# A change to a kernel

A Trainium2 kernel in raw Bass. Each change is traced through the code before it is run; then its result is given, and at the end why.

## The inputs

From the reference program:

~~~python
D_MODEL = 1024
BATCH = 1
SEQ = 256
DEPTH = 2
CHUNK = 64
Q_BLOCK = 128
ROPE_BASE = 10000.0
EPS = 1e-6
MLA_HEADS = 8
MLA_NOPE = 64
MLA_ROPE = 32
MLA_V = 64
MLA_Q_LORA = 256
MLA_KV_LORA = 128
FOX_HEADS = 8
FOX_DIM = 64
RET_HEADS = 4
RET_QK = 256
RET_V = 512
N_GROUPS = 4
EXPERTS_PER_GROUP = 8
N_EXPERTS = N_GROUPS * EXPERTS_PER_GROUP
TOP_K = 2
D_EXPERT = 512
MOE_BLOCK = 128
N_EVEN = (DEPTH + 1) // 2
N_ODD = DEPTH // 2
EVEN_IN = MLA_Q_LORA + MLA_KV_LORA + MLA_ROPE + 3 * FOX_HEADS * FOX_DIM + FOX_HEADS
EVEN_MIX = MLA_HEADS * MLA_V + FOX_HEADS * FOX_DIM
ODD_IN = 2 * RET_HEADS * RET_QK + 2 * RET_HEADS * RET_V
ODD_MIX = RET_HEADS * RET_V
kernel_name = 'hybrid_mla_fox_retention_hmoe'
_drawn_inputs = setup_inputs
def setup_inputs(seed: int = 0) -> dict:
    key = jax.random.key(seed)
    ks = jax.random.split(key, 24)
    nrm = lambda k, shape, fan_in: jax.random.normal(k, shape, jnp.float32) * (fan_in ** -0.5)
    gain = lambda k, shape: 1.0 + 0.02 * jax.random.normal(k, shape, jnp.float32)
    return {
        'x': jax.random.normal(ks[0], (BATCH, SEQ, D_MODEL), jnp.float32),
        'ln_mix_e': gain(ks[1], (N_EVEN, D_MODEL)),
        'w_in_e': nrm(ks[2], (N_EVEN, D_MODEL, EVEN_IN), D_MODEL),
        'ln_q_e': gain(ks[3], (N_EVEN, MLA_Q_LORA)),
        'w_uq_e': nrm(ks[4], (N_EVEN, MLA_Q_LORA, MLA_HEADS * (MLA_NOPE + MLA_ROPE)), MLA_Q_LORA),
        'ln_kv_e': gain(ks[5], (N_EVEN, MLA_KV_LORA)),
        'w_ukv_e': nrm(ks[6], (N_EVEN, MLA_KV_LORA, MLA_HEADS * (MLA_NOPE + MLA_V)), MLA_KV_LORA),
        'b_f_e': 3.0 + 0.5 * jax.random.normal(ks[7], (N_EVEN, FOX_HEADS), jnp.float32),
        'w_out_e': nrm(ks[8], (N_EVEN, EVEN_MIX, D_MODEL), EVEN_MIX),
        'ln_mix_o': gain(ks[9], (N_ODD, D_MODEL)),
        'w_in_o': nrm(ks[10], (N_ODD, D_MODEL, ODD_IN), D_MODEL),
        'w_out_o': nrm(ks[11], (N_ODD, ODD_MIX, D_MODEL), ODD_MIX),
        'ln_ffn': gain(ks[12], (DEPTH, D_MODEL)),
        'w_rg': nrm(ks[13], (DEPTH, D_MODEL, N_GROUPS), D_MODEL),
        'b_rg': 0.01 * jax.random.normal(ks[14], (DEPTH, N_GROUPS), jnp.float32),
        'w_re': nrm(ks[15], (DEPTH, D_MODEL, N_EXPERTS), D_MODEL),
        'b_re': 0.01 * jax.random.normal(ks[16], (DEPTH, N_EXPERTS), jnp.float32),
        'w_gate': nrm(ks[17], (DEPTH, N_EXPERTS, D_MODEL, D_EXPERT), D_MODEL),
        'w_up': nrm(ks[18], (DEPTH, N_EXPERTS, D_MODEL, D_EXPERT), D_MODEL),
        'w_down': nrm(ks[19], (DEPTH, N_EXPERTS, D_EXPERT, D_MODEL), D_EXPERT),
        'ln_f': gain(ks[20], (D_MODEL,)),
    }
def setup_inputs(seed=0):
    import zlib
    import numpy as np
    out = dict(_drawn_inputs(seed))
    spreads = {}
    factors = {'ln_q_e': 3.503, 'ln_f': 8.715, 'b_rg': 3.245, 'b_re': 3.544}
    for name, (base, spread) in spreads.items():
        noise = np.random.default_rng([zlib.crc32(name.encode()), seed]).standard_normal(out[name].shape)
        drawn = base * np.exp(spread * noise) if base else spread * noise
        out[name] = __import__('jax').numpy.asarray(drawn.astype(out[name].dtype))
    for name, factor in factors.items():
        out[name] = (out[name] * factor).astype(out[name].dtype)
    return out
~~~

## The kernel

This version passes the check below. Parts that the changes do not touch are left out, as marked.

~~~python
import concourse.bass as bass
from concourse import mybir
from contextlib import ExitStack
import numpy as np
F32 = mybir.dt.float32
F32R = mybir.dt.float32r
I32 = mybir.dt.int32
ACT = mybir.ActivationFunctionType
ALU = mybir.AluOpType
AX = mybir.AxisListType
P = 128
SEQ = 256
TC = SEQ // P
D = 1024
DC = D // P
EPS = 1e-6
Q_LORA, KV_LORA, ROPE, NOPE, VD = 256, 128, 32, 64, 64
HEADS = 8
QK = NOPE + ROPE
# ... lines 20 to 23 left out
RH, RQK, RV = 4, 256, 512
GROUPS, PER, EXPERTS, DE = 4, 8, 32, 512
NR = GROUPS + EXPERTS
SLOTS = 32
ROUNDS = SEQ // SLOTS
RING = 12
UNIT = 4096
EVEN_UNITS, ODD_UNITS = 7, 16
BODY_UNITS = 3 * PER
DEEP = 4
BIG = 1e30
SEG = ((0, 0, 128), (1, 128, 256))
# ... lines 36 to 42 stand in the diff
NFIXED = CONSTS["mla"][0]
NODD = 512 + RH * 384
class Steps:
    def __init__(self, names):
        self.names, self.next = list(names), 0
    def done(self, name):
        assert self.names[self.next] == name, (name, self.names[self.next])
        self.next += 1
        return 1
    def at(self, name):
        return self.names.index(name) + 1
def tables():
    c = np.zeros((P, NCONST), np.float32)
    def put(name, a):
        lo, hi = CONSTS[name]
        c[:, lo:hi] = a
# ... lines 59 to 69 left out
    a16 = phase(ROPE // 2).reshape(TC, P, 16).transpose(1, 0, 2).reshape(P, 32)
    put("cos", np.cos(a16))
    put("sin", np.sin(a16))
# ... lines 73 to 79 stand in the diff
    o[:, 0:256], o[:, 256:512] = np.cos(aT), np.sin(aT)
    for h in range(RH):
        g = np.log(1.0 - 2.0 ** (-5.0 - h))
# ... lines 83 to 87 left out
def build(nc, x_in, w_in_e, ln_q_e, w_uq_e, ln_kv_e, w_ukv_e, w_out_e,
          w_out_o, w_gate, w_up, w_down, ln_f, gains_turned, w_router, b_small, units_o, consts, consts_odd, out):
    ctx = ExitStack()
    with ctx:
        def sb(name, shape, dt=F32):
            return ctx.enter_context(nc.sbuf_tensor(name, shape, dt))
        def sem(name):
            return ctx.enter_context(nc.semaphore(name))
        base = (nc.sbuf_base + 31) // 32 * 32
        AT_A = RING * UNIT
# ... lines 98 to 105 stand in the diff
            return nc.alloc_sbuf_tensor_at(name, shape, dt, offset=base + 4 * floats)[tuple(slice(None) for _ in shape)]
# ... lines 107 to 113 stand in the diff
            def __init__(self, base):
                self.base, self.used = base, 0
            def __call__(self, n, pattern=None, **dims):
# ... lines 117 to 120 left out
        part = [at(s * UNIT, f"slot{s}_parts", [P, UNIT], F32R) for s in range(RING)]
# ... lines 122 to 147 left out
        raw = at(2 * UNIT, "residual_turned", [P, DC, SEQ])
# ... lines 149 to 153 left out
        yl = at(4 * UNIT + 3072, "y_low", [P, 4, SEQ], F32R)
        yh_last = at(AT_A, "y_high_last", [P, 4, SEQ], F32R)
# ... lines 156 to 161 stand in the diff
        gsel = at(AT_XN + 1536, "gsel", [P, TC, PER, SLOTS])
        act_g = at(AT_A + 2048, "act_g", [P, P])
        hid = at(AT_A + 2176, "hid", [P, P])
# ... lines 165 to 169 left out
        place = at(AT_A + 3840, "place", [P, TC, EXPERTS])
# ... lines 171 to 175 left out
        cut = Cut(small)
        wr = cut(2 * DC * NR, "p (l c n) -> p l c n", l=2, c=DC)
        small_vectors = cut(2 * NR + HEADS)
        br = small_vectors[:, 0:2 * NR].rearrange("p (l n) -> p l n", l=2)
# ... lines 180 to 182 left out
        all_ones = ones.broadcast_to([P, P])
        ss = cut(2)
        eps = cut(1)
        ms = cut(2)
        warm = cut(12)
        std = cut(2)
        rstd = cut(2)
# ... lines 190 to 192 left out
        pair_exp = cut(TC * GROUPS, "p (c g) -> p c g", c=TC)
        best1 = cut(TC * GROUPS, "p (c g) -> p c g", c=TC)
        best2 = cut(TC * GROUPS, "p (c g) -> p c g", c=TC)
# ... lines 196 to 211 stand in the diff
        gmax, first, sg4, p1 = (rt[:, 2 * k:2 * k + 2] for k in range(4))
        mc, more = rt[:, 12:13], rt[0:1, 13:14]
# ... lines 214 to 226 left out
        wk = [ctx.enter_context(nc.psum_tensor(f"wk{i}", [P, 512], F32)) for i in range(4)]
# ... lines 228 to 244 left out
        pe_s = sem("pe_steps")
        act_s = sem("act_steps")
        dve_s = sem("dve_steps")
        pool_s = sem("pool_steps")
# ... lines 249 to 262 left out
        O = {n: sem(f"o_{n}") for n in ("qT_done", "kT_done", "v_done", "sT_done", "sg_done", "y_done", "yT_done",
                                        "sq_done", "std_done",
                                        "ms_done", "rs_done", "ra_done", "yh_done", "out0", "out1", "out2", "out3")}
        def norm_steps(e):
            chunks = range(TC)
# ... lines 268 to 276 stand in the diff
                return {"act": act + ["fin:half1"], "dve": [f"fin:{s}" for s in ("u1", "u0", "r0", "xn0", "r1", "xn1")]}
            if e == "mix1":
                return {"dve": [f"{e}:xl{j}" for j in range(DC)] + [f"{e}:rs"],
                        "act": [f"{e}:xh{j}" for j in range(DC)] + [f"{e}:sq{b}" for b in range(4)] + [f"{e}:std"]}
            drains = [[f"{e}:xT{b}" for b in range(k, 4, 2)] for k in range(2)]
            return {"act": drains[0] + ["exh0", "exh1", "mix0:sa0", "mix0:sa1", "mix0:std"],
                    "dve": drains[1] + ["exl0", "exl1", "mix0:rs"], "pe": transposed}
        N = {e: norm_steps(e) for e in ("mix0", "ffn0", "mix1", "ffn1", "fin")}
        ATT_FILL = {0: ["KF1"], 2: ["VF0"], 3: ["CU"], 4: ["CT", "VF1"], 11: ["U0"]}
        att_pe = ["S0", "S1"]
        for a in range(16):
# ... lines 288 to 294 stand in the diff
                                      "QT0", "QT1", "QT2", "QT3"] + att_pe + [f"OUT0:{b}" for b in range(4)]
                   + router_pe(0) + router_pe(1))
# ... lines 297 to 301 left out
        A = Steps(N["mix0"]["act"] + ["Z0", "Z1", "sq4", "std4", "CQ", "kpe", "zabs", "zexp", "zln",
                                      "QA0", "QB0", "QA1", "QB1", "KN0", "KN2", "VM0", "QT0", "QT2"]
                  + att_act + N["ffn0"]["act"] + router_act(0) + N["mix1"]["act"] + N["ffn1"]["act"] + router_act(1)
                  + N["fin"]["act"])
# ... lines 306 to 310 left out
        att_dve += ["oh7", "o7"]
        V = Steps(N["mix0"]["dve"] + ["RR", "zlog", "ms4", "cqn", "kpe", "CK", "QF0", "QF1", "logf",
# ... lines 313 to 319 stand in the diff
            return ring[s].rearrange("p (c n) -> p c n", c=4)
        z_w = ring[0][:, 0:DC * ZC].rearrange("p (c n) -> p c n", c=DC)
# ... lines 322 to 458 left out
        def _(pool):
# ... lines 460 to 468 left out
            pool.dma_start(small_vectors, bcast(b_small[0:1, :], 2 * NR + HEADS)).then_inc(small_in, 16)
            pool.dma_start(wr.rearrange("p l c n -> p (l c n)"), w_router).then_inc(router_in, 16)
            for a in range(16):
# ... lines 472 to 476 left out
                last.then_inc(pool_s, G.done(f"n{a}"))
            links = [0]
            def link(ins):
                links[0] += 1
                ins.then_inc(chain_p, 1)
                pool.wait_ge(chain_p, links[0])
            def gating(l):
# ... lines 484 to 491 left out
                tt(gates.rearrange("p c (g j) -> p c g j", g=GROUPS), best[:, 0], best[:, 1], ALU.add
                   ).then_inc(pool_s, G.done(f"gates{l}"))
            def sum_squares(e, name, v):
                for b in range(1, 4):
                    pool.wait_ge(act_s, A.at(f"{e}:sq{b}"))
# ... lines 497 to 506 stand in the diff
            ident = C("ident")
            def project(dst, lhs, rhs, n=DC, first=True, last_one=True):
# ... lines 509 to 511 left out
            def tok(c):
                return slice(c * P, (c + 1) * P)
            def split_project(dst, stat, mov, split=None, pieces=2, n=DC, first=True, last_one=True, passed=None):
                for k in range(n):
# ... lines 516 to 519 left out
                    ins = nc.tensor.matmul(dst, sh, mh, start=(k == 0 and first), stop=False, skip_group_check=True)
                    if passed and k == 0:
                        ins.then_inc(odd_used, 1)
                    nc.tensor.matmul(dst, sh, ml, start=False, stop=False, skip_group_check=True)
                    last = nc.tensor.matmul(dst, sl, mh, start=False, stop=(k == n - 1 and last_one),
                                            skip_group_check=True)
# ... lines 526 to 530 left out
            def sums_of_squares(bank, squares):
                for c in range(TC):
                    last = nc.tensor.matmul(bank[:, c:c + 1], squares[:, 0, tok(c)], ones, start=True, stop=True)
                return last
# ... lines 535 to 688 left out
            def value_rows(c, quarters):
                hi, lo = (shaped(part[s_], UNIT, DC) for s_ in even_parts(3))
                for k in range(2 * quarters[0], 2 * quarters[-1] + 2):
                    if k % 2 == 0:
                        even_half(3)(k // 2)
                    for n, (st, mv) in enumerate(((exh, hi), (exh, lo), (exl, hi))):
                        last = nc.tensor.matmul(acc[2 if c == 0 else 0][:, :], st[:, k, tok(c)], mv[:, k, :],
                                                start=(k == 0 and n == 0), stop=(k == DC - 1 and n == 2),
                                                skip_group_check=True)
# ... lines 698 to 711 left out
                    nc.tensor.matmul(cu[:, 0:8], C("tri"), logf[:, 0, :], start=True, stop=True)
                    nc.tensor.matmul(cu[:, 8:16], C("tri"), logf[:, 1, :], start=True, stop=False)
# ... lines 714 to 761 left out
            for a in range(16):
                beside(a)
                pe.wait_ge(pool_s, G.at(f"n{a}"))
# ... lines 765 to 780 left out
            for b in range(4):
                even_out(1, b, 3).then_inc(pe_s, PE.done(f"OUT0:{b}"))
            def experts(l):
# ... lines 784 to 810 stand in the diff
                                last = nc.tensor.matmul(acc[2 * c + half][:, i * P:(i + 1) * P],
                                                        raw[:, 4 * half + i, tok(c)], ident, is_transpose=True,
                                                        start=(i == 0), stop=False, skip_group_check=True)
                    last.then_inc(pe_s, PE.done("raw"))
                def keep_running(bank, n, cols):
                    for _ in range(n):
# ... lines 817 to 833 stand in the diff
                nr = pe.value_load(rounds[0:1, l:l + 1], min_val=1, max_val=ROUNDS)
                with pe.Fori(0, nr) as r:
                    for i in range(GROUPS):
                        it = r * GROUPS + i
# ... lines 838 to 840 left out
                        def combine(quad, experts_=4, chunks=range(TC)):
                            pe.wait_ge(m["y_copied"], (it * PER + 4 * quad) * 2 + (1 + 2 * experts_))
                            pe.wait_ge(m["g_copied"], it * 2 + (quad + 2))
# ... lines 844 to 864 left out
                        def combine_last():
                            pe.wait_ge(m["y_copied"], (it * PER + PER) * 2 + 1)
                            pe.wait_ge(m["g_last_copied"], r + 1)
                            if l == 0:
                                for i in range(2):
                                    for b in range(4):
                                        rows = slice(32 * b, 32 * b + 32)
                                        last = nc.tensor.matmul(turned_total[2 * b + i], y_last[rows, i * P:(i + 1) * P],
                                                                g_last[rows, :], start=False, stop=False,
                                                                skip_group_check=True)
                                        if i:
                                            last.then_inc(m[f"bank{b}"], 1)
# ... lines 877 to 879 left out
                            for turn in range(2):
                                if turn:
                                    pe.wait_ge(m["last_half_combined"], r * 4 + 4)
                                for c in range(TC):
                                    for j in ((c + turn) % 2, (c + turn) % 2 + 2):
                                        rows = slice(32 * j, 32 * j + 32)
                                        last = nc.tensor.matmul(
                                            acc[2 * c + j // 2][:, (j % 2) * 256:(j % 2 + 1) * 256], g_last[rows, tok(c)],
                                            y_last[rows, :], start=False, stop=False, skip_group_check=True)
                                        if turn == 0:
# ... lines 890 to 900 stand in the diff
                                    for k in range(4):
                                        for c in range(TC):
# ... lines 903 to 908 left out
                            def up_or_gate(part):
                                here(3 * e + part)
                                w_ = wide(moe_slot(l, i * BODY_UNITS + 3 * e + part))
                                for k in range(DC):
                                    if part == 0 and e % 4 == 0 and k % 4 == 0:
                                        pe.wait_ge(m[f"xg_copied{k // 4}"], it * 2 + (quad + 1))
# ... lines 915 to 920 left out
                            if e % 4 == 0:
                                pe.wait_ge(m["gsel_ready"], it + 1)
# ... lines 923 to 1063 left out
        def _(act):
# ... lines 1065 to 1078 left out
            def root(e, c, rest=None):
                act.wait_ge(act_s, A.at(f"{e}:sa{c}"))
                nc.scalar.activation(std[:, c:c + 1], ss[:, c:c + 1], ACT.Sqrt, scale=1.0 / D,
                                     bias=eps[:, 0:1] if rest is None else rest[:, c:c + 1]
                                     ).then_inc(act_s, A.done(f"{e}:std{c}"))
# ... lines 1084 to 1096 left out
            def high(u_slot, h_slot, n, first, done, pieces=2, which=None):
                for i in range(pieces) if which is None else (which,):
# ... lines 1099 to 1101 left out
                    nc.scalar.activation(part[h_slot][:, cols], ring[u_slot][:, cols], ACT.Copy).then_inc(done, 1)
# ... lines 1103 to 1113 left out
            for c in range(TC):
                act.wait_ge(x_in_sem[c], 16)
                root_mean("mix0", c, xn[:, c, :])
            act.wait_ge(act_s, A.at("mix0:sa1"))
# ... lines 1118 to 1124 stand in the diff
            for c in range(TC):
                act.wait_ge(pe_s, PE.at(f"Z{c}"))
                nc.scalar.activation(zc[:, c, :], wk[c][:, 0:ZC], ACT.Copy, scale=rstd[:, c:c + 1]
# ... lines 1128 to 1135 left out
            nc.scalar.activation(r4, s4, ACT.Sqrt).then_inc(act_s, A.done("std4"))
# ... lines 1137 to 1142 left out
            nc.scalar.activation(k96T[64:96, :, :], wk[1][64:96, None, SEQ:2 * SEQ].broadcast_to([32, HEADS, SEQ]),
                                 ACT.Copy).then_inc(act_s, A.done("kpe"))
            nc.scalar.activation(zabs, zlog, ACT.Abs).then_inc(act_s, A.done("zabs"))
            act.wait_ge(act_s, A.at("zabs"))
            nc.scalar.activation(zexp, zabs, ACT.Exp, scale=-1.0).then_inc(act_s, A.done("zexp"))
            act.wait_ge(act_s, A.at("zexp"))
            nc.scalar.activation(zabs, zexp, ACT.Ln, bias=ones[:, 0:1]).then_inc(act_s, A.done("zln"))
            preload(ACT.Exp)
            banks = {"QA0": 0, "QB0": 2, "QA1": 1, "QB1": 3}
            for c in range(TC):
                for i, name in enumerate(("QA", "QB")):
                    act.wait_ge(pe_s, PE.at(f"{name}{c}"))
                    nc.scalar.activation(q_tok[:, c, i * 384:(i + 1) * 384], wk[banks[f"{name}{c}"]][:, 0:384], ACT.Copy,
                                         scale=QK ** -0.5).then_inc(act_s, A.done(f"{name}{c}"))
# ... lines 1157 to 1174 left out
            def weights(a):
                act.wait_ge(dve_s, V.at(f"m{a}"))
                for c, lo, n in SEG:
                    last = nc.scalar.activation(prob[:, a % DEEP, lo:lo + n], prob[:, a % DEEP, lo:lo + n], ACT.Exp,
                                                bias=nmx[:, a % DEEP, c:c + 1], accum_out=sm[:, a % DEEP, c:c + 1])
# ... lines 1180 to 1184 left out
            for a in range(16):
                if a == 3:
                    act.wait_ge(pe_s, PE.at("VF0"))
                    nc.scalar.activation(vf[:, 0, :], acc[2], ACT.Copy, scale=rstd[:, 0:1]).then_inc(act_s, A.done("VF0"))
# ... lines 1189 to 1203 left out
            def experts(l, arrived):
                m = M[l]
                e_ = f"ffn{l}"
                for b in range(4):
# ... lines 1208 to 1221 stand in the diff
                                         wk[bank][:, :].rearrange("p (a k) -> p a k", k=DC), ACT.Copy,
                                         scale=rstd[:, c:c + 1]).then_inc(act_s, A.done(f"{e_}:xs{n}"))
# ... lines 1224 to 1233 left out
                with act.Fori(0, nr) as r:
                    for i in range(GROUPS):
                        it = r * GROUPS + i
                        for e in range(PER):
                            n_ = it * PER + e
                            if e % 4 == 0:
                                act.wait_ge(m["gath_ready"], it * 4 + (e // 2 + 1))
# ... lines 1241 to 1251 left out
                            if e % 4 == 0:
                                act.wait_ge(m["combined"], it * 2 + (e // 4 + 1))
# ... lines 1254 to 1293 left out
            def values(hp):
                for c in range(TC):
                    b, d = got(f"v{c}", hp)
                    act.wait_ge(dve_s, V.at("mix1:rs"))
                    ins = nc.scalar.activation(vr[:, c, :], b[:, :], ACT.Copy, scale=row_r2[:, c:c + 1])
# ... lines 1299 to 1354 left out
            _, summed = experts(1, lambda b: act.wait_ge(O[f"out{b}"], RH))
            def arrived(c):
                summed(c)
                if c:
                    act.wait_ge(dve_s, V.at("fin:u1"))
# ... lines 1360 to 1364 left out
        def _(dve):
# ... lines 1366 to 1370 left out
            tt, ts, stt = nc.vector.tensor_tensor, nc.vector.tensor_scalar, nc.vector.scalar_tensor_tensor
# ... lines 1372 to 1468 left out
            def drain_o(pair):
                dve.wait_ge(pe_s, PE.at(f"O{pair}"))
                bank = wk[3][:, 0:SEQ]
# ... lines 1472 to 1478 left out
            def logits(a):
# ... lines 1480 to 1484 left out
                if a < 8:
                    ins = tt(pr, sc[:, 0:384], masks[:, 0:384], ALU.add)
                else:
                    for c, lo, n in SEG:
                        ins = stt(pr[:, lo:lo + n], sc[:, lo:lo + n], cum[:, c, a - 8:a - 7],
                                  masks[:, 384 + lo:384 + lo + n], ALU.add, ALU.add)
                ins.then_inc(dve_s, V.done(f"s{a}"))
                dve.wait_ge(dve_s, V.at(f"s{a}"))
                for c, lo, n in SEG:
                    ins = nc.vector.reduce_max(mx[:, a % DEEP, c:c + 1], pr[:, lo:lo + n], AX.X)
# ... lines 1495 to 1502 left out
            for a in range(16):
# ... lines 1504 to 1515 left out
                if a == 5:
                    dve.wait_ge(pe_s, PE.at("VF1"))
                    ts(vf[:, 1, :], acc[0], rstd[:, 1:2], None, ALU.mult).then_inc(dve_s, V.done("VF1"))
                if a >= 3 and a % 2:
                    drain_o((a - 3) // 2)
                if a < 14:
                    logits(a + 2)
                    if 3 <= a < 11:
# ... lines 1524 to 1549 stand in the diff
                nc.vector.reduce_max(gmax, gl, AX.X)
                link(nc.vector.reduce_max(best1, ea, AX.X))
                tt(oh4, gl, wide_of(gmax, GROUPS), ALU.is_equal)
# ... lines 1553 to 1559 left out
                tt(t4, gl, wide_of(gmax, GROUPS), ALU.subtract).then_inc(dve_s, V.done(f"gd{l}"))
# ... lines 1561 to 1569 left out
                dve.wait_ge(pe_s, PE.at(f"ct{l}"))
                link(nc.vector.reduce_max(mc, wk[3][:, 0:32], AX.X))
                link(ts(rt[0:1, 14:14 + ROUNDS - 1], C("more", 1), mc[0:1, :], None, ALU.is_lt))
# ... lines 1573 to 1586 stand in the diff
                link(nc.vector.reciprocal(share1, spot))
                tt(share2, pair_exp, share1, ALU.mult)
                dve.wait_ge(act_s, A.at(f"ge{l}"))
                nc.vector.reciprocal(p1, sg4).then_inc(dve_s, V.done(f"share{l}"))
                dve.wait_ge(rounds_set[l], 1)
                for n in ("hid_done", "g_copied", "y_copied"):
                    dve.sem_inc(m[n], 1)
                nr = dve.value_load(rounds[0:1, l:l + 1], min_val=1, max_val=ROUNDS)
# ... lines 1595 to 1601 stand in the diff
                            ins = tt(gsel[:, c], sel[:, c], gt, ALU.mult)
                        ins.then_inc(m["gsel_ready"], 1)
                        for e in range(PER):
                            n_ = it * PER + e
                            if e % 4 == 0:
                                dve.wait_ge(m["gath_ready"], it * 4 + (e // 2 + 2))
# ... lines 1608 to 1621 left out
                            if e % 4 == 0:
                                dve.wait_ge(m["g_ready"], it * 2 + (e // 4 + 1))
                                dve.wait_ge(m["combined"], it * 2 + (e // 4 + 1))
# ... lines 1625 to 1634 left out
                            if e == 5:
                                if i == GROUPS - 1:
                                    ts(place[:, :, :], place[:, :, :], float(SLOTS), None, ALU.subtract
                                       ).then_inc(m["place_moved"], 1)
# ... lines 1639 to 1645 stand in the diff
            def low_x(j):
                dve.wait_ge(act_s, A.at(f"mix1:xh{j}"))
# ... lines 1648 to 1661 left out
            def rotate(hp):
                for j, (name, dst) in enumerate((("q", qT), ("k", kT))):
                    b, d = got(name, hp)
                    src = b[:, :].rearrange("p (m t) -> p m t", m=2)
                    tt(ra, src, cosT, ALU.mult).then_inc(O["ra_done"], 1)
                    tt(rb, src, sinT, ALU.mult).then_inc(d, 1)
                    k = odd_use(name, hp)[1]
                    dve.wait_ge(O["ra_done"], (2 * hp + j + 1))
                    dve.wait_ge(d, (k + 2))
                    tt(dst[:, 0, :], ra[:, 0, :], rb[:, 1, :], ALU.subtract)
                    tt(dst[:, 1, :], rb[:, 0, :], ra[:, 1, :], ALU.add).then_inc(O[f"{name}T_done"], 1)
                    dve.wait_ge(O[f"{name}T_done"], (hp + 1))
# ... lines 1674 to 1681 left out
            def finish(hp):
# ... lines 1683 to 1689 left out
                for c in range(TC):
# ... lines 1691 to 1694 left out
                    dve.sem_inc(O["y_done"], 1)
            def low_T(hp):
                y_ = (yh_last, yl_last) if hp == RH - 1 else (yh, yl)
                for c in range(TC):
                    b, d = got(f"T{c}", hp)
                    dve.wait_ge(O["yh_done"], (2 * hp + c + 1))
# ... lines 1701 to 1703 left out
                    dve.sem_inc(O["yT_done"], 1)
# ... lines 1705 to 1708 left out
            dve.wait_ge(act_s, A.at("mix1:std"))
            link(nc.vector.reciprocal(row_r, std))
            tt(row_r2, row_r, row_r, ALU.mult).then_inc(dve_s, V.done("mix1:rs"))
            dve.wait_ge(dve_s, V.at("mix1:rs"))
# ... lines 1713 to 1715 left out
            for h in range(RH):
# ... lines 1717 to 1719 left out
                if h < RH - 1:
# ... lines 1721 to 1727 left out
                    else:
                        decay(h + 1)
# ... lines 1730 to 1736 stand in the diff
                    summed(1)
                else:
                    dve.wait_ge(act_s, A.at("fin:sa0"))
                tt(x[:, c, :], total[:, c, :], gain_o[:, :], ALU.mult).then_inc(dve_s, V.done(f"fin:u{c}"))
            for c in range(TC):
                dve.wait_ge(act_s, A.at(f"fin:std{c}"))
                nc.vector.reciprocal(rstd[:, c:c + 1], std[:, c:c + 1]).then_inc(dve_s, V.done(f"fin:r{c}"))
                dve.wait_ge(dve_s, V.at(f"fin:r{c}"))
                cols = slice(0, 1024 if c == 0 else 512)
                ts(x[:, c, cols], x[:, c, cols], rstd[:, c:c + 1], None, ALU.mult
                   ).then_inc(dve_s, V.done(f"fin:xn{c}"))
_INS = ['x', 'w_in_e', 'ln_q_e', 'w_uq_e', 'ln_kv_e', 'w_ukv_e', 'w_out_e', 'w_out_o', 'w_gate', 'w_up',
        'w_down', 'ln_f']
def turned(inputs):
    gains = np.stack([inputs["ln_mix_e"][0], inputs["ln_ffn"][0], inputs["ln_mix_o"][0], inputs["ln_ffn"][1]])
# ... lines 1752 to 1758 stand in the diff
    vg = [[wo[:, :, 2 * RH * RQK + (RH * m + h) * RV:2 * RH * RQK + (RH * m + h + 1) * RV] for h in range(RH)]
          for m in range(2)]
# ... lines 1761 to 1776 left out
~~~

## The check

Each version is built for the chip and then run in the instruction-level simulator with its race detector on. The run must end, and the outputs must be finite and agree with the reference within bounds. A version can fail by a data race, a semaphore race, a deadlock, NaN or inf, wrong values, a read of memory that it has not written, or a refusal by the build. The simulator fills memory that was never written with NaN and refuses most reads of bytes that still belong to an earlier tile. The race detector takes semaphore waits and drains, with what follows from them, as order. Queue order serves between TensorE's matmuls and transposes, except in the row-tile case below; on another engine it does not order a compute instruction's write after an earlier compute instruction's read, whatever the distance. It also counts as data races, when nothing orders them, two engines on one PSUM bank and 32-partition quadrant, reads included; two matmuls from different row tiles of one tiling mode into one bank and quadrant; and two Pool instructions in which different Q7 cores both read or both write the same 16 partitions, the cores being counted from each operand's start partition. A wait on an engine's compute instruction covers its earlier compute instructions. Most reads of SBUF or PSUM bytes last written under another tensor's name are refused, padding included.

## Change 1, to the kernel above

~~~diff
--- before.py
+++ after.py
@@ -36,7 +36,7 @@
 CONSTS = {}
 _at = 0
 for _n, _w in (("ident", 128), ("tri", 128), ("cos", 32), ("sin", 32), ("iota", 32), ("arg4", 4), ("arg8", 8),
-               ("more", ROUNDS - 1), ("pick", 8), ("mla", 384), ("fox", 384)):
+               ("more", ROUNDS - 1), ("pick", 32), ("row4", 32), ("mla", 384), ("fox", 384)):
     CONSTS[_n] = (_at, _at + _w)
     _at += _w
 NCONST = _at
@@ -73,7 +73,8 @@
     put("iota", 1 + np.arange(SLOTS)[None, :])
     put("arg4", np.arange(GROUPS)[None, :] - GROUPS)
     put("arg8", np.arange(PER)[None, :] - PER)
-    put("pick", p[:, None] % 32 == np.arange(HEADS)[None, :])
+    put("pick", p[:, None] % 32 == np.arange(32)[None, :])
+    put("row4", np.broadcast_to(np.arange(32)[None, :] == GROUPS, (P, 32)))
     put("more", SLOTS * np.arange(1, ROUNDS)[None, :])
     o = np.zeros((P, NODD), np.float32)
     aT = phase(RQK // 2).T
@@ -98,8 +99,8 @@
         NA = 4416
         AT_XN = AT_A + NA
         AT_CONST = AT_XN + TC * D
-        AT_SMALL = AT_CONST + 384
-        whole = sb("whole", [P, AT_SMALL + 1008])
+        AT_SMALL = AT_CONST + 436
+        whole = sb("whole", [P, AT_SMALL + 936])
         pick = sb("pick", [P, HEADS], F32R)
         rounds = sb("rounds", [1, 2], I32)
         def at(floats, name, shape, dt=F32):
@@ -107,7 +108,7 @@
         ring = [at(s * UNIT, f"ring{s}", [P, UNIT]) for s in range(RING)]
         xn = at(AT_XN, "xn", [P, TC, D])
         const = at(AT_CONST, "const", [P, NFIXED])
-        small = at(AT_SMALL, "small", [P, 1008])
+        small = at(AT_SMALL, "small", [P, 936])
         def C(name, rows=P):
             return const[0:rows, CONSTS[name][0]:CONSTS[name][1]]
         class Cut:
@@ -156,6 +157,7 @@
         yl_last = at(AT_A + 1024, "y_low_last", [P, 4, SEQ], F32R)
         xnT = at(AT_XN, "xnT", [P, DC, SEQ])
         sq = at(AT_A + 2048, "squares", [P, 4, 2 * SEQ])
+        sums = at(AT_A, "router_sums", [P, 2, SEQ])
         rows = at(AT_A, "scaled_rows", [P, TC, DC, P])
         xg = at(AT_XN, "xg", [P, DC, 4 * SLOTS])
         sel = at(AT_XN + 1024, "sel", [P, TC, PER, SLOTS])
@@ -196,16 +198,13 @@
         spot = cut(TC * GROUPS, "p (c g) -> p c g", c=TC)
         share1 = cut(TC * GROUPS, "p (c g) -> p c g", c=TC)
         share2 = cut(TC * GROUPS, "p (c g) -> p c g", c=TC)
-        zlog = cut(16, "p (c h) -> p c h", c=TC)
-        zabs = cut(16, "p (c h) -> p c h", c=TC)
-        zexp = cut(16, "p (c h) -> p c h", c=TC)
-        logf = cut(16, "p (c h) -> p c h", c=TC)
-        cum = cut(16, "p (c h) -> p c h", c=TC)
+        forget = cut(80)
+        zlog, zabs, zexp, logf, cum = (forget[:, 16 * i:16 * i + 16].rearrange("p (c h) -> p c h", c=TC) for i in range(5))
+        lg = forget[:, 0:2 * NR].rearrange("p (c n) -> p c n", c=TC)
         mx = cut(2 * DEEP, "p (b c) -> p b c", b=DEEP)
         nmx = cut(2 * DEEP, "p (b c) -> p b c", b=DEEP)
         sm = cut(2 * DEEP, "p (b c) -> p b c", b=DEEP)
         rsm = cut(2 * DEEP, "p (b c) -> p b c", b=DEEP)
-        lg = cut(2 * NR, "p (c n) -> p c n", c=TC)
         oh4 = cut(8, "p (c n) -> p c n", c=TC)
         t4 = cut(8, "p (c n) -> p c n", c=TC)
         rt = cut(22)
@@ -268,9 +267,9 @@
             transposed = [f"{e}:xT{i}" for i in range(4)]
             if e in ("ffn0", "ffn1"):
                 copies = (lambda b: [f"{e}:raw{b}"]) if e == "ffn1" else (lambda b: [])
-                return {"dve": [f"{e}:xn{b}" for b in range(4)] + [f"{e}:rs", f"{e}:lg"],
+                return {"dve": [f"{e}:xn{b}" for b in range(4)] + [f"{e}:sums", f"{e}:rs", f"{e}:lg"],
                         "act": sum([[f"{e}:sq{b}"] + copies(b) for b in range(4)], [])
-                        + [f"{e}:std"] + [f"{e}:xs{n}" for n in range(4)]}
+                        + [f"{e}:sums", f"{e}:std"] + [f"{e}:xs{n}" for n in range(4)]}
             act = sum([[f"{e}:sa{c}", f"{e}:std{c}"] for c in chunks], [])
             dve = [f"{e}:xn{c}" for c in chunks]
             if e == "fin":
@@ -288,7 +287,7 @@
             att_pe += ATT_FILL.get(a, []) + [f"T{a}"]
             att_pe += ([f"S{a + 2}"] if a < 14 else []) + ([f"O{a // 2 - 1}"] if a and a % 2 == 0 else [])
         att_pe += ["O7"]
-        router_pe = lambda l: ([f"ss{l}", f"lg{l}"] + [f"tr{l}:{n}" for n in range(4)] + (["raw"] if l else [])
+        router_pe = lambda l: ([f"st{l}", f"tr{l}:0", f"lg{l}", f"tr{l}:1", f"tr{l}:2", f"tr{l}:3"] + (["raw"] if l else [])
                                + [f"ct{l}", f"rk{l}"])
         PE = Steps(N["mix0"]["pe"] + ["Z0", "Z1", "RR", "QF0", "CQ", "CK", "QF1", "QA0", "QB0", "QA1", "QB1",
                                       "KN0", "KN1", "KN2", "KN3", "VM0", "VM1", "KF0",
@@ -313,7 +312,7 @@
                                       "rope0", "rope1", "KN1", "KN3", "VM1", "KF0", "QT1", "QT3"] + att_dve
                   + N["ffn0"]["dve"] + router_dve(0) + N["mix1"]["dve"]
                   + N["ffn1"]["dve"] + router_dve(1) + N["fin"]["dve"])
-        G = Steps([f"n{a}" for a in range(16)] + ["sum0", "gates0", "sum_odd", "sum1", "gates1"])
+        G = Steps([f"n{a}" for a in range(16)] + ["gates0", "sum_odd", "gates1"])
         def wide(s):
             return ring[s].rearrange("p (c n) -> p c n", c=DC)
         def tall(s):
@@ -497,10 +496,8 @@
                     link(nc.gpsimd.tensor_tensor(v[:, 0, :], v[:, 0, :], v[:, b, :], ALU.add))
                 nc.gpsimd.tensor_tensor(v[:, 0, 0:SEQ], v[:, 0, 0:SEQ], v[:, 0, SEQ:], ALU.add
                                         ).then_inc(pool_s, G.done(name))
-            sum_squares("ffn0", "sum0", sq)
             gating(0)
             sum_squares("mix1", "sum_odd", sq_odd)
-            sum_squares("ffn1", "sum1", sq)
             gating(1)
         @block.tensor
         def _(pe):
@@ -784,27 +781,57 @@
                 m = M[l]
                 e_ = f"ffn{l}"
                 pe.wait_ge(router_in, 16)
-                for k in range(DC):
-                    if k == 6:
-                        pe.wait_ge(pool_s, G.at(f"sum{l}"))
-                        sums_of_squares(wk[1], sq).then_inc(pe_s, PE.done(f"ss{l}"))
-                    pe.wait_ge(dve_s, V.at(f"{e_}:xn{k // 2}"))
-                    for c in range(TC):
-                        last = nc.tensor.matmul(wk[0][:, c * 64:c * 64 + NR], xnT[:, k, tok(c)], wr[:, l, k, :],
-                                                start=(k == 0 and c == 0), stop=(k == DC - 1), skip_group_check=True)
-                last.then_inc(pe_s, PE.done(f"lg{l}"))
-                row_banks = (2, 3, 1, 2)
-                for n in range(4):
-                    if n == 2:
-                        pe.wait_ge(act_s, A.at(f"{e_}:std"))
-                    if n == 3:
-                        pe.wait_ge(act_s, A.at(f"{e_}:xs0"))
+                lgT = wk[0][:, :].rearrange("p (i t) -> p i t", i=2)
+                opened = set()
+                def stream(j, i, weights, moving, last=False):
+                    rows_ = slice(32 * j, 32 * j + weights.shape[-1])
+                    ins = nc.tensor.matmul(lgT[rows_, i, :], weights, moving, start=j not in opened, stop=last,
+                                           skip_group_check=True)
+                    opened.add(j)
+                    return ins
+                def squares_of(k, j):
+                    stream(j, 1, C("row4"), sq[:, k // 2, (k % 2) * SEQ:(k % 2 + 1) * SEQ])
+                def experts_of(k, j):
+                    return stream(j, 0, wr[:, l, k, GROUPS:], xnT[:, k, :])
+                def groups_of(k, j):
+                    return stream(j, 1, wr[:, l, k, 0:GROUPS], xnT[:, k, :])
+                for b in range(2):
+                    pe.wait_ge(act_s, A.at(f"{e_}:sq{b}"))
+                    pe.wait_ge(dve_s, V.at(f"{e_}:xn{b}"))
+                for part in (squares_of, experts_of, groups_of):
+                    for k in range(4):
+                        part(k, k)
+                for b in range(2, 4):
+                    pe.wait_ge(act_s, A.at(f"{e_}:sq{b}"))
+                    squares_of(2 * b, 0)
+                    squares_of(2 * b + 1, 1)
+                    pe.wait_ge(dve_s, V.at(f"{e_}:xn{b}"))
+                    experts_of(2 * b, 2)
+                    experts_of(2 * b + 1, 3)
+                    groups_of(2 * b, 0)
+                    last = groups_of(2 * b + 1, 1)
+                last.then_inc(pe_s, PE.done(f"st{l}"))
+                row_banks = (2, 3, 0, 2)
+                def turn_rows(n):
                     for i in range(4):
                         last = nc.tensor.transpose(wk[row_banks[n]][:, i * P:(i + 1) * P],
                                                    xnT[:, 4 * (n % 2) + i, tok(n // 2)], ident)
                     last.then_inc(pe_s, PE.done(f"tr{l}:{n}"))
+                turn_rows(0)
+                pe.wait_ge(act_s, A.at(f"{e_}:sums"))
+                pe.wait_ge(dve_s, V.at(f"{e_}:sums"))
+                for c in range(TC):
+                    nc.tensor.matmul(wk[1][:, c * 64:c * 64 + 32], sums[:, 0, tok(c)], C("pick"), start=True, stop=True)
+                    last = nc.tensor.matmul(wk[1][:, c * 64 + 32:c * 64 + 40], sums[:, 1, tok(c)], C("pick")[:, 0:8],
+                                            start=True, stop=True)
+                last.then_inc(pe_s, PE.done(f"lg{l}"))
+                turn_rows(1)
+                turn_rows(2)
+                pe.wait_ge(act_s, A.at(f"{e_}:xs0"))
+                turn_rows(3)
                 if l == 1:
                     pe.wait_ge(act_s, A.at(f"{e_}:raw3"))
+                    pe.wait_ge(dve_s, V.at(f"{e_}:xn3"))
                     for c in range(TC):
                         for half in range(2):
                             for i in range(4):
@@ -817,17 +844,17 @@
                         nc.tensor.matmul(wk[bank][:, 0:cols], ident, small[:, 0:cols], start=True, stop=True)
                 if l == 0:
                     pe.wait_ge(dve_s, V.at(f"{e_}:lg"))
-                    keep_running(0, 2, 512)
+                    keep_running(1, 2, 512)
                 pe.wait_ge(act_s, A.at(f"{e_}:xs1"))
                 pe.wait_ge(dve_s, V.at(f"asg{l}"))
                 a_ = [asg[:, c, :, :].rearrange("p g j -> p (g j)") for c in range(TC)]
                 nc.tensor.matmul(wk[3][:, 0:32], all_ones, a_[0], start=True, stop=False)
                 nc.tensor.matmul(wk[3][:, 0:32], all_ones, a_[1], start=False, stop=True).then_inc(pe_s, PE.done(f"ct{l}"))
-                nc.tensor.matmul(wk[0][:, 0:32], C("tri"), a_[0], start=True, stop=True)
-                nc.tensor.matmul(wk[0][:, 32:64], C("tri"), a_[1], start=True, stop=False)
-                nc.tensor.matmul(wk[0][:, 32:64], all_ones, a_[0], start=False, stop=True).then_inc(pe_s, PE.done(f"rk{l}"))
+                nc.tensor.matmul(wk[1][:, 0:32], C("tri"), a_[0], start=True, stop=True)
+                nc.tensor.matmul(wk[1][:, 32:64], C("tri"), a_[1], start=True, stop=False)
+                nc.tensor.matmul(wk[1][:, 32:64], all_ones, a_[0], start=False, stop=True).then_inc(pe_s, PE.done(f"rk{l}"))
                 pe.wait_ge(act_s, A.at(f"{e_}:xs3"))
-                keep_running(1, 2, 256)
+                keep_running(0, 2, 256)
                 for n in ("y_ready", "combined"):
                     pe.sem_inc(m[n], 1)
                 pe.wait_ge(rounds_set[l], 1)
@@ -890,11 +917,11 @@
                                             last.then_inc(m["last_half_combined"], 1)
                                     if turn:
                                         last.then_inc(m["combined0" if c == 0 else "combined"], 1)
-                        pe.wait_ge(m["sel_ready"], it + 1)
                         for e in range(PER):
                             n_ = it * PER + e
                             quad = e // 4
                             if e % 4 == 0:
+                                pe.wait_ge(m["sel_ready"], it * 2 + (quad + 1))
                                 pe.wait_ge(m["g_copied"], it * 2 + (quad + 1))
                                 for half in range(2):
                                     b = wk[2 - half]
@@ -1118,7 +1145,7 @@
             nc.scalar.activation(std, ss, ACT.Sqrt, scale=1.0 / D, bias=eps[:, 0:1]
                                  ).then_inc(act_s, A.done("mix0:std"))
             act.wait_ge(const_in, 16)
-            nc.scalar.activation(pick[:, :], C("pick"), ACT.Copy)
+            nc.scalar.activation(pick[:, :], C("pick")[:, 0:HEADS], ACT.Copy)
             link(nc.scalar.activation(nc_parts[:, :], const[:, 0:SEQ], ACT.Copy, scale=0.0))
             even_high_of(1, 4)
             act.wait_ge(dve_s, V.at("mix0:rs"))
@@ -1208,14 +1235,15 @@
                     arrived(b)
                     nc.scalar.activation(sq[:, b, :], acc[b], ACT.Square).then_inc(act_s, A.done(f"{e_}:sq{b}"))
                     if l == 1:
-                        act.wait_ge(dve_s, V.at(f"{e_}:xn{b}"))
                         nc.scalar.activation(raw[:, 2 * b:2 * b + 2, :], acc[b].rearrange("p (k t) -> p k t", k=2), ACT.Copy
                                              ).then_inc(act_s, A.done(f"{e_}:raw{b}"))
-                act.wait_ge(pe_s, PE.at(f"ss{l}"))
-                nc.scalar.activation(std, wk[1][:, 0:2], ACT.Sqrt, scale=1.0 / D, bias=eps[:, 0:1]
-                                     ).then_inc(act_s, A.done(f"{e_}:std"))
+                act.wait_ge(pe_s, PE.at(f"st{l}"))
+                nc.scalar.activation(sums[:, 1, :], wk[0][:, SEQ:], ACT.Copy).then_inc(act_s, A.done(f"{e_}:sums"))
+                act.wait_ge(pe_s, PE.at(f"lg{l}"))
+                nc.scalar.activation(std, wk[1][:, 0:2 * 64].rearrange("p (c n) -> p c n", c=TC)[:, :, NR], ACT.Sqrt,
+                                     scale=1.0 / D, bias=eps[:, 0:1]).then_inc(act_s, A.done(f"{e_}:std"))
                 act.wait_ge(dve_s, V.at(f"{e_}:rs"))
-                for n, bank in enumerate((2, 3, 1, 2)):
+                for n, bank in enumerate((2, 3, 0, 2)):
                     c, half = n // 2, n % 2
                     act.wait_ge(pe_s, PE.at(f"tr{l}:{n}"))
                     nc.scalar.activation(rows[:, c, :, half * 64:(half + 1) * 64].rearrange("p k a -> p a k"),
@@ -1524,26 +1552,27 @@
                         even_low_of(5 + (a - 3) // 4, 4, (a - 3) % 4)
                     invert(a + 2)
             drain_o(7)
-            def experts(l):
+            def experts(l, arrived):
                 m = M[l]
                 e_ = f"ffn{l}"
                 dve.wait_ge(gains_in, 16)
                 for b in range(4):
-                    dve.wait_ge(act_s, A.at(f"{e_}:sq{b}"))
+                    arrived(b)
                     tt(xnT[:, 2 * b:2 * b + 2, :], acc[b].rearrange("p (k t) -> p k t", k=2),
                        gains[:, 1 + 2 * l, 2 * b:2 * b + 2, None].broadcast_to([P, 2, SEQ]), ALU.mult
                        ).then_inc(dve_s, V.done(f"{e_}:xn{b}"))
+                dve.wait_ge(pe_s, PE.at(f"st{l}"))
+                nc.vector.tensor_copy(sums[:, 0, :], wk[0][:, 0:SEQ]).then_inc(dve_s, V.done(f"{e_}:sums"))
                 dve.wait_ge(act_s, A.at(f"{e_}:std"))
                 nc.vector.reciprocal(rstd, std).then_inc(dve_s, V.done(f"{e_}:rs"))
                 dve.wait_ge(dve_s, V.at(f"{e_}:rs"))
-                dve.wait_ge(pe_s, PE.at(f"lg{l}"))
                 for c in range(TC):
-                    last = stt(lg[:, c, :], wk[0][:, c * 64:c * 64 + NR], rstd[:, c:c + 1], br[:, l, :],
+                    last = stt(lg[:, c, :], wk[1][:, c * 64:c * 64 + NR], rstd[:, c:c + 1], br[:, l, :],
                                ALU.mult, ALU.add)
                 last.then_inc(dve_s, V.done(f"{e_}:lg"))
                 dve.wait_ge(dve_s, V.at(f"{e_}:lg"))
-                ea = lg[:, :, GROUPS:].rearrange("p c (g j) -> p c g j", g=GROUPS)
-                gl = lg[:, :, 0:GROUPS]
+                ea = lg[:, :, 0:EXPERTS].rearrange("p c (g j) -> p c g j", g=GROUPS)
+                gl = lg[:, :, EXPERTS:]
                 ar4 = C("arg4")[:, None, :].broadcast_to([P, TC, GROUPS])
                 ar8 = C("arg8")[:, None, None, :].broadcast_to([P, TC, GROUPS, PER])
                 one, two = best[:, 0], best[:, 1]
@@ -1573,14 +1602,16 @@
                 link(nc.vector.reduce_sum(more, rt[0:1, 14:14 + ROUNDS - 1], AX.X))
                 ts(rounds[0:1, l:l + 1], more, 1.0, None, ALU.add).then_inc(rounds_set[l], 1)
                 dve.wait_ge(pe_s, PE.at(f"rk{l}"))
-                rank = wk[0][:, 0:64].rearrange("p (c e) -> p c e", c=TC)
+                rank = wk[1][:, 0:64].rearrange("p (c e) -> p c e", c=TC)
                 link(tt(place[:, :, :], rank, asg[:, :, :, :].rearrange("p c g j -> p c (g j)"), ALU.mult))
                 def choose(i):
-                    slots = C("iota")[:, None, :].broadcast_to([P, PER, SLOTS])
-                    for c in range(TC):
-                        pl = place[:, c, i * PER:(i + 1) * PER][:, :, None].broadcast_to([P, PER, SLOTS])
-                        ins = tt(sel[:, c], pl, slots, ALU.is_equal)
-                    ins.then_inc(m["sel_ready"], 1)
+                    slots = C("iota")[:, None, :].broadcast_to([P, 4, SLOTS])
+                    for quad in range(2):
+                        for c in range(TC):
+                            e = i * PER + 4 * quad
+                            pl = place[:, c, e:e + 4][:, :, None].broadcast_to([P, 4, SLOTS])
+                            ins = tt(sel[:, c, 4 * quad:4 * quad + 4], pl, slots, ALU.is_equal)
+                        ins.then_inc(m["sel_ready"], 1)
                 choose(0)
                 dve.wait_ge(act_s, A.at(f"ee{l}"))
                 link(ts(spot, pair_exp, 1.0, None, ALU.add))
@@ -1595,7 +1626,7 @@
                 with dve.Fori(0, nr) as r:
                     for i in range(GROUPS):
                         it = r * GROUPS + i
-                        dve.wait_ge(m["sel_ready"], it + 1)
+                        dve.wait_ge(m["sel_ready"], it * 2 + 2)
                         dve.wait_ge(pool_s, G.at(f"gates{l}"))
                         for c in range(TC):
                             gt = gates[:, c, i * PER:(i + 1) * PER][:, :, None].broadcast_to([P, PER, SLOTS])
@@ -1639,7 +1670,7 @@
                                     dve.wait_ge(m["place_moved"], r + 1)
                                 choose((i + 1) % GROUPS)
                 return lambda c: dve.wait_ge(m["combined0" if c == 0 else "combined"], nr * (GROUPS * 2) + c)
-            experts(0)
+            experts(0, lambda b: dve.wait_ge(pe_s, PE.at(f"OUT0:{b}")))
             def odd_low_of(j, which=None):
                 h_slot, s_ = odd_parts(j)
                 low(s_, h_slot, UNIT, lambda n: dve.wait_ge(odd_high, (4 * j + n + 1)), odd_low, 4, which)
@@ -1730,7 +1761,7 @@
                         odd_low_of(4 * h + 6)
                         finish(h + 1)
                         odd_low_of(4 * h + 7)
-            summed = experts(1)
+            summed = experts(1, lambda b: dve.wait_ge(O[f"out{b}"], RH))
             dve.wait_ge(final_gain_in, 16)
             for c in (1, 0):
                 if c:
@@ -1752,7 +1783,7 @@
     gains = np.asarray(gains).reshape(4, DC, P).transpose(2, 0, 1).reshape(P, 4 * DC)
     w = np.concatenate([inputs["w_rg"], inputs["w_re"]], axis=2)
     w = np.asarray(w).reshape(2, DC, P, NR).transpose(2, 0, 1, 3).reshape(P, 2 * DC * NR)
-    b = np.concatenate([inputs["b_rg"], inputs["b_re"]], axis=1).reshape(1, 2 * NR)
+    b = np.concatenate([inputs["b_re"], inputs["b_rg"]], axis=1).reshape(1, 2 * NR)
     wo = np.asarray(inputs["w_in_o"])[0].reshape(DC, P, -1).transpose(1, 0, 2)
     qk = [np.concatenate([wo[:, :, h * RQK:(h + 1) * RQK], wo[:, :, (RH + h) * RQK:(RH + h + 1) * RQK]], axis=2)
           for h in range(RH)]
~~~

### Trace

1. The diff, hunk by hunk.
 - CONSTS: `pick` widens from 8 to 32 columns and `row4` (32) is new; `put` fills both.
 - Layout: the const room goes 384 → 436 floats, `small` goes 1008 → 936, and `sums` is new at AT_A.
 - Cuts: `forget` (80) holds zlog..cum, and `lg` is laid over its first 72 columns.
 - Step lists: `sums` is added for ACT and DVE, PE gets st/tr/lg in a new order, and Pool loses sum0 and sum1.
 - PE router: logits and squares are streamed turned into wk[0], then turned back into wk[1]. Row banks become (2,3,0,2), and the rank goes to wk[1].
 - PE gather: `sel_ready` is now counted per quad.
 - ACT: `pick` copy is sliced, the wait on xn before `raw` is dropped, the wk[0] copy is added, and std reads wk[1].
 - DVE: `experts(l, arrived)` waits on PE and no longer on ACT's `sq`. The wk[0] copy is added, lg is split the other way round, and `choose` runs by quads.
 - Host: the bias is now experts first.

2. Sizes. NFIXED was 128+128+32+32+32+4+8+7+8 = 379. It is now 379+24+32 = 435, which fits 436. `forget` is 5*16 = 80, the same as the five old cuts, and the separate lg of 72 is gone: 1008-72 = 936. The total shrinks by 20 floats, so space closes.

3. Step order. PE issues st, tr0, lg, tr1, tr2, tr3, raw (l=1), ct, rk, as in `router_pe`. ACT does sq/raw pairs, sums, std, xs0..3. DVE does xn0..3, sums, rs, lg. Pool does gates0, sum_odd, gates1. No assertion of `Steps` is met. The waits form no cycle: st needs sq and xn, both `sums` need st, lg needs both `sums`, std needs lg, rs needs std, and xs0 needs rs.

4. Do the streamed values come out right? For k=0..3, `squares_of(k, k)` starts quadrant j=k with start=True and 32 weight columns, so rows 32j..32j+31 of columns 256..511 are written. `experts_of(k, k)` has start=False on columns 0..255. The bits there were cleared, so it overwrites. `groups_of` has 4 weight columns and adds on rows 32j..32j+3, where `row4` put zeros because its only one is at column 4. For b=2, squares and groups of k=4,5 go to j=0,1 and experts to j=2,3. For b=3, k=6,7 do the same. Every k appears once for each kind. A second start in a quadrant would clear the other half's bits, but `opened` prevents it. The operands span all 128 contraction rows and differ only by column tile, which the Trainium skill's PSUM page allows in one bank.

5. Turning back. `C("pick")` sums the four quadrants: experts land at c*64+0..31, and `C("pick")[:, 0:8]` puts groups at 32..35 and the square sum at 36. NR is 36, and std reads `[:, :, NR]`. The bias is `b_re` then `b_rg`, and `ea` takes 0:32 while `gl` takes 32:36. `wr` keeps groups first, and the slices `GROUPS:` and `0:GROUPS` match that. Values agree.

6. Is `sums` safe over `scaled_rows`? Both start at AT_A. ACT writes rows only after rs, which follows std, which follows PE's lg, the last reader of `sums`. In layer 1, `yh_last` and `yl_last` lie there too; the output matmuls that read them precede st on PE. The first read of `sums` follows the ACT and DVE writes by two waits. It closes.

7. Is lg over zlog..cum safe? All are slices of `small`, so the name is the same. The DVE write of lg is behind st, hence behind PE's reads of logf and behind ACT's sq0, which follows its uses of zabs and zexp. The cum reads in `logits` are covered by DVE's waits on `s{a}`. It closes.

8. `sel_ready`. `choose(0)` gives 2. At it=0 the PE waits for 1 at quad 0 and 2 at quad 1, and DVE waits for 2. At it=1 the waits are 3, 4 and 4, and at the last trip of a round, it=3, they are 7, 8 and 8. Each call of `choose` adds 2. The counts fit.

9. Now the acc banks. ACT has `arrived(b)` and then `nc.scalar.activation(sq[:, b, :], acc[b], ACT.Square)`. DVE now has `arrived(b)` and then `tt(xnT[:, 2 * b:2 * b + 2, :], acc[b]...)`. DVE's wait used to be `dve.wait_ge(act_s, A.at(f"{e_}:sq{b}"))`, which put its read behind ACT's. Does another wait do this? For layer 0 the DVE wait is `PE.at(f"OUT0:{b}")`, a PE step. For layer 1 both engines wait on the same thing, `O[f"out{b}"]` at RH. The next waits on ACT in DVE's stream come after the four xn, at std. On ACT the first following wait is `PE.at(f"st{l}")`. PE waits for sq0 and xn0 only afterwards, so it orders neither against the other.

10. Does a read against a read count? The PSUM page says ScalarE reading with VectorE reading on one bank × quadrant raises PSUM_COLLISION, and the readers can get wrong data. The check counts this as a data race, reads included. Both instructions span all of acc[b], 128 partitions, so every quadrant is shared. At b=0 of layer 0, sq0 and xn0 are unordered. The same holds for b=1..3 and for layer 1.

11. Layer 1 adds another pair. The copy into `raw` reads acc[b] on ACT, and its `act.wait_ge(dve_s, V.at(f"{e_}:xn{b}"))` is gone. PE's new wait on xn3 before the raw transposes protects only PE's write to acc, not these two reads.

12. The wk[0] copies. ACT waits on st and copies `wk[0][:, SEQ:]`; DVE waits on the same st and copies `wk[0][:, 0:SEQ]`. The columns are disjoint, but [P, 512] F32 is one 2 KiB bank, and all partitions are shared. Nothing orders the two: a second conflict of the same kind.

13. The remaining banks. wk[1] is read by ACT for std and then by DVE for lg through rs, so it is ordered. tr2 writes wk[0] after PE has waited on both `sums`. tr3 writes wk[2] after xs0. The rank writes wk[1] after asg, itself computed from lg. `keep_running(0, 2, 256)` follows xs3. These close.

14. Weighing. Arithmetic, space, step order and semaphore counts hold. The removed `sq` wait leaves the Square on ACT and the gain multiply on DVE unordered on acc[0] in the first router, on every build. The wk[0] copies come next, and the `raw` copies in layer 1 after that. The lines left out could order these reads only through an unseen wait between the engines inside the loop, and the DVE loop is printed whole. The forecast is a data race by PSUM bank conflict, first met at ffn0's acc reads.

Verdict before the run: it fails with a data race (chance of passing: 4 in 100).

### Result

The version was refused by the build.

~~~text
AssertionError: SBUF tensor small_63 offset=225360 not aligned to 32
  line 1806, in kernel: build(nc, *args)
  line 111, in build: small = at(AT_SMALL, "small", [P, 936])
  line 107, in at: return nc.alloc_sbuf_tensor_at(name, shape, dt, offset=base + 4 * floats)[tuple(slice(None) for _ in shape)]
~~~

## Why change 1 failed

Another version passed the same check. Against the failing version (the hunks that bear on the fault; 3 others are left out):

~~~diff
--- before.py
+++ after.py
@@ -99,7 +99,7 @@
         NA = 4416
         AT_XN = AT_A + NA
         AT_CONST = AT_XN + TC * D
-        AT_SMALL = AT_CONST + 436
+        AT_SMALL = AT_CONST + 440
         whole = sb("whole", [P, AT_SMALL + 936])
         pick = sb("pick", [P, HEADS], F32R)
         rounds = sb("rounds", [1, 2], I32)
@@ -781,13 +781,12 @@
                 m = M[l]
                 e_ = f"ffn{l}"
                 pe.wait_ge(router_in, 16)
-                lgT = wk[0][:, :].rearrange("p (i t) -> p i t", i=2)
                 opened = set()
                 def stream(j, i, weights, moving, last=False):
                     rows_ = slice(32 * j, 32 * j + weights.shape[-1])
-                    ins = nc.tensor.matmul(lgT[rows_, i, :], weights, moving, start=j not in opened, stop=last,
+                    ins = nc.tensor.matmul(wk[i][rows_, 0:SEQ], weights, moving, start=(i, j) not in opened, stop=last,
                                            skip_group_check=True)
-                    opened.add(j)
+                    opened.add((i, j))
                     return ins
                 def squares_of(k, j):
                     stream(j, 1, C("row4"), sq[:, k // 2, (k % 2) * SEQ:(k % 2 + 1) * SEQ])
@@ -1235,10 +1233,11 @@
                     arrived(b)
                     nc.scalar.activation(sq[:, b, :], acc[b], ACT.Square).then_inc(act_s, A.done(f"{e_}:sq{b}"))
                     if l == 1:
+                        act.wait_ge(dve_s, V.at(f"{e_}:xn{b}"))
                         nc.scalar.activation(raw[:, 2 * b:2 * b + 2, :], acc[b].rearrange("p (k t) -> p k t", k=2), ACT.Copy
                                              ).then_inc(act_s, A.done(f"{e_}:raw{b}"))
                 act.wait_ge(pe_s, PE.at(f"st{l}"))
-                nc.scalar.activation(sums[:, 1, :], wk[0][:, SEQ:], ACT.Copy).then_inc(act_s, A.done(f"{e_}:sums"))
+                nc.scalar.activation(sums[:, 1, :], wk[1][:, 0:SEQ], ACT.Copy).then_inc(act_s, A.done(f"{e_}:sums"))
                 act.wait_ge(pe_s, PE.at(f"lg{l}"))
                 nc.scalar.activation(std, wk[1][:, 0:2 * 64].rearrange("p (c n) -> p c n", c=TC)[:, :, NR], ACT.Sqrt,
                                      scale=1.0 / D, bias=eps[:, 0:1]).then_inc(act_s, A.done(f"{e_}:std"))
@@ -1552,12 +1551,12 @@
                         even_low_of(5 + (a - 3) // 4, 4, (a - 3) % 4)
                     invert(a + 2)
             drain_o(7)
-            def experts(l, arrived):
+            def experts(l):
                 m = M[l]
                 e_ = f"ffn{l}"
                 dve.wait_ge(gains_in, 16)
                 for b in range(4):
-                    arrived(b)
+                    dve.wait_ge(act_s, A.at(f"{e_}:sq{b}"))
                     tt(xnT[:, 2 * b:2 * b + 2, :], acc[b].rearrange("p (k t) -> p k t", k=2),
                        gains[:, 1 + 2 * l, 2 * b:2 * b + 2, None].broadcast_to([P, 2, SEQ]), ALU.mult
                        ).then_inc(dve_s, V.done(f"{e_}:xn{b}"))
~~~

The rule comes from the message: the offset of a tensor placed in SBUF must be a multiple of 32 bytes. `at` passes `offset=base + 4 * floats`, and `base = (nc.sbuf_base + 31) // 32 * 32` is already rounded, so `4 * floats` must be a multiple of 32. That means a multiple of 8 floats.

AT_A is 12*4096 = 49152. AT_CONST is 49152 + 4416 + 2048 = 55616, a multiple of 8. `AT_SMALL = AT_CONST + 436` gives 56052 floats, or 224208 bytes. The reported 225360 less 224208 leaves a base of 1152 = 36*32. The offset 225360 is 7042*32 + 16, so the assertion fires at `small = at(AT_SMALL, "small", [P, 936])`, before any instruction is built.

In the kernel before the change, 384 = 48*8 kept the offset aligned. The repair's `AT_SMALL = AT_CONST + 440` has 440 = 55*8, giving 56056 floats and byte 224224 + 1152 = 225376 = 7043*32. The const table needs 435 floats, so 5 are padding. This cures the refusal: the tensor really moves to an aligned start. The size of `whole` is still 16 floats per partition below the earlier one, 1376 against 1392 after AT_CONST.

On a chip. The build refuses this version, so no program exists and nothing reaches a chip.

The trace in hindsight. Step 2 went wrong. It wrote "It is now 379+24+32 = 435, which fits 436" and closed space on size alone, assuming that any whole number of floats was a legal start. The printed `+ 31) // 32 * 32` on `base`, and 384 being a multiple of 8, should have prompted 436*4 = 1744 = 54*32 + 16. Step 14 repeated the error with "Arithmetic, space, step order and semaphore counts hold". Its forecast and the verdict, a data race, therefore named the wrong kind of failure: the build refused the version before any race could be checked.

Steps 9 to 12 named conflicts that this build never reached: `sq` against `xn` on acc[b], `raw` against `xn` in layer 1, and the two `sums` copies from one bank wk[0]. Not run. The code and the PSUM page's bank × quadrant rule support them. The passing version has none of the three: DVE waits on `A.at(f"{e_}:sq{b}")` again, ACT waits on `V.at(f"{e_}:xn{b}")` before `raw` again, and the streams go to `wk[i]`, so ACT copies from wk[1] and DVE from wk[0].

To carry over. When a change moves the start of a tensor placed by a hand-computed offset, check the new byte offset against the 32-byte alignment as well as the room. Do this before any question of order, because a refusal by the build comes ahead of every race.
